# A change to a kernel

A Trainium2 kernel in Tile for eight cores. Each change is traced through the code before it is run; then its result is given, and at the end why.

## The inputs

From the reference program:

~~~python
D_MODEL = 1024
BATCH = 1
SEQ = 128
DEPTH = 1
DEC_BATCH = 1
DEC_SEQ = 1024
PAST_LEN = 128
GRID_W = 64
F_WIDTH = D_MODEL
F_GROUPS = 4
F_GROUP_W = F_WIDTH // F_GROUPS
D_INNER = 2 * D_MODEL
SSD_HEAD_DIM = 64
SSD_HEADS = D_INNER // SSD_HEAD_DIM
SSD_GROUPS = 8
D_STATE = 128
CONV_K = 3
CONV_DIM = D_INNER + 2 * SSD_GROUPS * D_STATE
CHUNK = 128
EPS = 1e-6
IN_WIDTH = 2 * F_WIDTH + D_INNER + CONV_DIM + 2 * SSD_HEADS + 2 * D_MODEL
kernel_name = "hybrid_fnet_ssd_prefix_diffusion_step"
_drawn_inputs = setup_float32
def setup_float32(seed: int = 0) -> dict:
    key = jax.random.key(0)
    ks = jax.random.split(key, 26)
    nrm = lambda k, shape, s: jax.random.normal(k, shape, jnp.float32) * s
    def dt_bias(k):
        u = jax.random.uniform(k, (DEPTH, SSD_HEADS), jnp.float32)
        dt0 = jnp.exp(u * (math.log(0.1) - math.log(0.001)) + math.log(0.001))
        return dt0 + jnp.log(-jnp.expm1(-dt0))
    st_shape = (DEC_BATCH, DEPTH, SSD_HEADS, SSD_HEAD_DIM, D_STATE)
    return {
        "x_prompt": nrm(ks[0], (BATCH, SEQ, D_MODEL), 1.0),
        "x_sample": nrm(ks[1], (DEC_BATCH, DEC_SEQ, D_MODEL), 1.0),
        "c": nrm(ks[2], (DEC_BATCH, D_MODEL), 1.0),
        "state_ssd_fwd": nrm(ks[3], st_shape, 0.05),
        "state_ssd_bwd": nrm(ks[4], st_shape, 0.05),
        "c_ctx": nrm(ks[5], (D_MODEL,), 1.0),
        "ada_w": nrm(ks[6], (DEPTH, D_MODEL, 3 * D_MODEL), 0.5 * D_MODEL ** -0.5),
        "ada_b": nrm(ks[7], (DEPTH, 3 * D_MODEL), 0.02),
        "pre_norm_w": 1.0 + nrm(ks[8], (DEPTH, D_MODEL), 0.1),
        "post_norm_w": 1.0 + nrm(ks[9], (DEPTH, D_MODEL), 0.1),
        "w_in": nrm(ks[10], (DEPTH, D_MODEL, IN_WIDTH), D_MODEL ** -0.5),
        "conv_w": nrm(ks[11], (DEPTH, CONV_K, CONV_DIM), CONV_K ** -0.5),
        "conv_b": nrm(ks[12], (DEPTH, CONV_DIM), 0.02),
        "dt_bias_fwd": dt_bias(ks[13]),
        "dt_bias_bwd": dt_bias(ks[14]),
        "a_log_fwd": jnp.log(jax.random.uniform(ks[15], (DEPTH, SSD_HEADS), jnp.float32, 1.0, 16.0)),
        "a_log_bwd": jnp.log(jax.random.uniform(ks[16], (DEPTH, SSD_HEADS), jnp.float32, 1.0, 16.0)),
        "d_skip": 1.0 + nrm(ks[17], (DEPTH, SSD_HEADS), 0.1),
        "ssd_norm_w": 1.0 + nrm(ks[18], (DEPTH, D_INNER), 0.1),
        "fnet_w": nrm(ks[19], (DEPTH, F_WIDTH, F_WIDTH), F_WIDTH ** -0.5),
        "w_branch_f": nrm(ks[20], (DEPTH, F_WIDTH, D_MODEL), F_WIDTH ** -0.5),
        "w_branch_s": nrm(ks[21], (DEPTH, D_INNER, D_MODEL), D_INNER ** -0.5),
        "w_out": nrm(ks[22], (DEPTH, D_MODEL, D_MODEL), D_MODEL ** -0.5),
    }
def setup_float32(seed=0):
    import zlib
    import numpy as np
    out = dict(_drawn_inputs(seed))
    spreads = {}
    factors = {}
    for name, (base, spread) in spreads.items():
        noise = np.random.default_rng([zlib.crc32(name.encode()), seed]).standard_normal(out[name].shape)
        drawn = base * np.exp(spread * noise) if base else spread * noise
        out[name] = __import__('jax').numpy.asarray(drawn.astype(out[name].dtype))
    for name, factor in factors.items():
        out[name] = (out[name] * factor).astype(out[name].dtype)
    return out
def setup_inputs():
    return {k: jnp.asarray(v).astype(jnp.bfloat16) for k, v in setup_float32(0).items()}
~~~

## The kernel

This version passes the check below.

~~~python
import numpy as np
import ml_dtypes
import concourse.bass as bass
from concourse import mybir
from concourse.libnrt import PhysicalAddress, get_dma_mask_from_physical, logical_to_physical_core_id
F32 = mybir.dt.float32
BF = mybir.dt.bfloat16
ACT = mybir.ActivationFunctionType
OP = mybir.AluOpType
GROUPS = [list(range(8))]
EPS = 1e-6
ENG = mybir.EngineType
def input_shard_spec():
    return {}
def _bf(a):
    return np.ascontiguousarray(a).astype(ml_dtypes.bfloat16)
def _tables():
    i = np.arange(128)
    ident = np.eye(128)
    le = (i[:, None] <= i[None, :]).astype(np.float64)
    ge = (i[:, None] >= i[None, :]).astype(np.float64)
    gt = (i[:, None] > i[None, :]).astype(np.float64)
    lt = (i[:, None] < i[None, :]).astype(np.float64)
    ones = np.ones((128, 128))
    lp = 2 * np.pi * ((i[:, None] * i[None, :]) % 128) / 128
    np_ = 1.0 / np.sqrt(128 * 256)
    consts = np.stack([ident, le, ge, gt, lt, ones, np.cos(lp) * np_, -np.sin(lp) * np_], axis=1)
    w = np.arange(256)
    cs = np.zeros((2, 256, 129))
    for h in range(2):
        k = 64 * h + np.arange(64)
        th = 2 * np.pi * ((w[:, None] * k[None, :]) % 256) / 256
        cs[h, :, 0:64] = np.cos(th)
        cs[h, :, 64] = np.cos(2 * np.pi * ((w * (128 + 64 * h)) % 256) / 256)
        cs[h, :, 65:129] = np.sin(th)
    cs8 = np.stack([cs[g % 2] for g in range(8)])
    t, u = np.arange(1024), np.arange(576)
    th = 2 * np.pi * ((4 * (t // 64)[:, None] * (u // 64)[None, :] + (t % 64)[:, None] * (u % 64)[None, :]) % 64) / 64
    n = 1.0 / 512
    tab = np.stack([np.cos(th) * n, -np.sin(th) * n])
    return _bf(consts), _bf(cs8), _bf(tab)
def kernel(tc, ins, outs):
    nc = tc.nc
    v, a, g, pe, sy = nc.vector, nc.scalar, nc.gpsimd, nc.tensor, nc.sync
    consts_np, cs_np, tab_np = _tables()
    consts_d = nc.inline_tensor(consts_np, name="k_consts")
    cs_d = nc.inline_tensor(cs_np, name="k_cs")
    tab_d = nc.inline_tensor(tab_np, name="k_tab")
    blk_d = nc.inline_tensor(np.kron(np.eye(16), np.ones((8, 8))).astype(np.float32), name="k_blk")
    pid = sy.partition_id()
    win = ins["w_in"][0].rearrange("(k p) n -> p k n", p=128)
    ncd = nc.allow_non_contiguous_dma(reason="narrow weight columns")
    with ncd, tc.sbuf_pool(name="sb", bufs=1) as sb, tc.psum_pool(name="ps", bufs=1) as ps:
        def T(shape, name, tag=None, dtype=BF, bufs=1):
            return sb.tile(list(shape), dtype, name=name, tag=tag or name, bufs=bufs)
        def mmt(dtype=F32, shape=(128, 512)):
            return ps.tile(list(shape), dtype, name="mm", tag="mm", bufs=3)
        def tpt(shape):
            return ps.tile(list(shape), BF, name="tp", tag="tp", bufs=1)
        def load_a(t, src):
            tc.keep_in_program_order(a.dma_start(out=t, in_=src))
        def load(t, src):
            tc.keep_in_program_order(sy.dma_start(out=t, in_=src))
        def gather0(bufs, pieces):
            with tc.collective(replica_groups=GROUPS, shared_outs=bufs, sems=len(pieces), alternate_barrier_sems=True) as cc:
                for arm in tc.SwitchCoreId([ENG.Pool], n=256):
                    rank = arm.logical % 8
                    base = arm.logical - rank
                    phys = [logical_to_physical_core_id(base + r, arm.node_id_4, trn_type="TRN2") for r in range(8)]
                    masks_ = [get_dma_mask_from_physical(p, phys[0]) for p in phys]
                    if rank:
                        pa = PhysicalAddress.from_phys(phys[0])
                        for i, (dst, src, _) in enumerate(pieces):
                            cc.remote_dma(dst(rank), src, remote_sem=cc.sems[i], pid=pa.pnc, routing_id=pa.rid, dma_engine_mask=masks_[rank])
                    else:
                        cc.wait_entry_barrier(synchronizes=bufs)
                        total = sum(bin(m_).count("1") for m_ in masks_[1:])
                        for i, (_, _, buf) in enumerate(pieces):
                            cc.wait_inc(cc.sems[i], total, acquire=[buf])
        cst = T([128, 8, 128], "cst")
        ident = cst[:, 0, :]
        masks = cst[:, 1:3, :]
        ones = cst[:, 5, :]
        hT = T([128, 8, 1152], "hT")
        ada_all = T([128, 8, 6], "ada_all", dtype=F32)
        s1 = T([128, 8, 2], "s1", dtype=F32)
        sh = T([128, 8, 2], "sh", dtype=F32)
        xT = T([128, 4, 1152], "xT")
        xdt = T([128, 9, 2, 256], "xdt")
        Bt = T([128, 9, 128], "Bt")
        sz = T([128, 9, 256], "sz")
        dt = T([128, 9, 8], "dt", dtype=F32)
        da = T([128, 9, 8], "da")
        ecs = T([128, 9, 8], "ecs", dtype=F32)
        cd = T([128, 9, 8], "cd", dtype=F32)
        nh = T([128, 16], "nh", dtype=F32)
        parf = T([128, 64], "parf", dtype=F32)
        v.memset(nh[:], -0.5)
        epsc = T([128, 2], "epsc", dtype=F32)
        v.memset(epsc[:, 0:1], EPS)
        v.memset(epsc[:, 1:2], 4 * EPS)
        xo = T([128, 1152], "xo", "T8")
        crow = T([16, 128], "crow")
        adw = T([128, 8, 384], "adw", "T6")
        adr = T([3, 128], "adr")
        prow = T([34, 128], "prow")
        wx = T([128, 8, 512], "wx", "W", bufs=3)
        wdt = T([128, 8, 8], "wdt")
        blk = T([128, 128], "blk", "T1x", dtype=F32)
        load_a(cst[:, 0:1, :], consts_d[:, 0:1, :])
        load_a(crow[0:8, :], ins["c"][0].rearrange("(k p) -> k p", p=128))
        load_a(crow[8:16, :], ins["c_ctx"].rearrange("(k p) -> k p", p=128))
        load_a(blk[:], blk_d[:, :])
        load(xo[:, 0:1024], ins["x_sample"][0, bass.ds(pid * 128, 128), :])
        load(xo[:, 1024:1152], ins["x_prompt"][0, bass.ds(pid * 16, 16), :].rearrange("t (j n) -> (t j) n", n=128))
        load(adw[:], ins["ada_w"][0].rearrange("(k p) n -> p k n", p=128)[:, :, bass.ds(pid * 384, 384)])
        load(adr[:], ins["ada_b"][0, bass.ds(pid * 384, 384)].rearrange("(j p) -> j p", p=128))
        load(prow[0:8, :], ins["pre_norm_w"][0].rearrange("(k p) -> k p", p=128))
        load(prow[8:16, :], ins["post_norm_w"][0].rearrange("(k p) -> k p", p=128))
        load(wx[:, :, 0:256], win[:, :, bass.ds(pid * 256 + 4096, 256)])
        hrow = T([1, 20], "hrow")
        onesr = T([1, 128], "onesr")
        v.memset(onesr[:], 1.0)
        load(prow[16:18, :], ins["ssd_norm_w"][0, bass.ds(pid * 256, 256)].rearrange("(b p) -> b p", p=128))
        cw, cb = ins["conv_w"][0], ins["conv_b"][0]
        for b in range(2):
            load(prow[18 + 3 * b:21 + 3 * b, :], cw[:, bass.ds(pid * 256 + 128 * b, 128)])
        load(prow[24:27, :], cw[:, bass.ds(pid * 128 + 2048, 128)])
        load(prow[27:30, :], cw[:, bass.ds(pid * 128 + 3072, 128)])
        load(prow[30:32, :], cb[bass.ds(pid * 256, 256)].rearrange("(b p) -> b p", p=128))
        load(prow[32:33, :], cb[bass.ds(pid * 128 + 2048, 128)].unsqueeze(0))
        load(prow[33:34, :], cb[bass.ds(pid * 128 + 3072, 128)].unsqueeze(0))
        for o, n in ((0, "dt_bias_fwd"), (4, "dt_bias_bwd"), (8, "a_log_fwd"), (12, "a_log_bwd"), (16, "d_skip")):
            load(hrow[:, o:o + 4], ins[n][:, bass.ds(pid * 4, 4)])
        ss = T([128, 3], "ss", dtype=F32)
        rs = T([128, 2], "rs", dtype=F32)
        ms = T([128, 2], "ms", dtype=F32)
        xn = T([128, 1152], "xn", "T4")
        xs = T([128, 2, 4, 144], "xs", "c1")
        xg = T([128, 4, 8, 2, 144], "xg", "A")
        raws = {}
        segs = ((0, 512, 1), (512, 512, 513), (1024, 128, 1027))
        def xbc_raw(blk):
            raw = T([128, 1156], "raw", bufs=2)
            v.memset(raw[:, 0:1], 0.0)
            v.memset(raw[:, 1025:1027], 0.0)
            v.memset(raw[:, 1155:1156], 0.0)
            raws[blk] = raw
        def xbc(blk, sg_):
            if sg_ == 0:
                xbc_raw(blk)
            lo, n, o = segs[sg_]
            m = mmt()
            for k in range(8):
                pe.matmul(m[:, 0:n], lhsT=wx[:, k, 128 * blk:128 * blk + 128], rhs=hT[:, k, lo:lo + n], start=k == 0, stop=k == 7)
            a.copy(raws[blk][:, o:o + n], m[:, 0:n])
        def warm(n):
            w = ps.tile([128, 512], F32, name="warm", tag="y", bufs=2)
            for _ in range(n):
                pe.matmul(w[:, 0:128], lhsT=ident, rhs=ident, start=True, stop=True)
        def late_params():
            tp = tpt((128, 34))
            pe.transpose(tp[:, 0:34], prow[0:34, :], ident[0:34, 0:34])
            v.tensor_copy(out=parf[:, 16:18], in_=tp[:, 16:18])
            v.tensor_scalar(out=parf[:, 18:34], in0=tp[:, 18:34], scalar1=0.5, scalar2=None, op0=OP.mult)
            m = ps.tile([128, 512], F32, name="sc", tag="y", bufs=2)
            pe.matmul(m[:, 0:20], lhsT=onesr[:], rhs=hrow[:], start=True, stop=True)
            v.tensor_copy(out=parf[:, 34:54], in_=m[:, 0:20])
        with tc.manual_schedule(engines={ENG.DVE, ENG.Activation, ENG.PE}):
            th = T([128, 16], "th", dtype=F32)
            cps = tpt((128, 16))
            pe.transpose(cps[:], crow[:], ident[0:16, 0:16])
            a.activation(th[:], cps[:], ACT.Tanh, scale=0.5)
            sc_c = T([128, 2, 8], "sc_c")
            warm(16)
            t1 = T([128, 16], "t1", dtype=F32)
            v.scalar_tensor_tensor(out=t1[:], in0=th[:], scalar=1.0, in1=cps[:], op0=OP.add, op1=OP.mult)
            v.tensor_scalar(out=sc_c[:].rearrange("p c k -> p (c k)"), in0=t1[:], scalar1=0.5, scalar2=None, op0=OP.mult)
            a.activation(ms[:, 1:2], nh[:, 0:1], ACT.Abs_reciprocal_sqrt)
            jk = T([128, 1024], "jk", "T2", bufs=3)
            a.activation(jk[:, 0:512], xo[:, 0:512], ACT.Square, accum_out=ss[:, 0:1])
            jk2 = T([128, 1024], "jk", "T2", bufs=3)
            v.tensor_tensor_reduce(out=jk2[:, 0:512], in0=xo[:, 512:1024], in1=xo[:, 512:1024], scale=1.0, scalar=0.0, op0=OP.mult, op1=OP.add, accum_out=ss[:, 1:2])
            v.tensor_tensor_reduce(out=jk2[:, 512:640], in0=xo[:, 1024:1152], in1=xo[:, 1024:1152], scale=1.0, scalar=0.0, op0=OP.mult, op1=OP.add, accum_out=ss[:, 2:3])
            pst = ps.tile([128, 1], F32, name="pst", tag="y", bufs=2)
            pe.matmul(pst[:], lhsT=blk[:], rhs=ss[:, 2:3], start=True, stop=True)
            warm(10)
            v.tensor_tensor(out=ms[:, 0:1], in0=ss[:, 0:1], in1=ss[:, 1:2], op=OP.add)
            a.activation(rs[:, 1:2], pst[:], ACT.Abs_reciprocal_sqrt, scale=1.0 / 1024, bias=epsc[:, 0:1])
            a.activation(rs[:, 0:1], ms[:, 0:1], ACT.Abs_reciprocal_sqrt, scale=1.0 / 1024, bias=epsc[:, 0:1])
            v.tensor_scalar(out=xn[:, 0:1024], in0=xo[:, 0:1024], scalar1=rs[:, 0:1], scalar2=None, op0=OP.mult)
            v.tensor_scalar(out=xn[:, 1024:1152], in0=xo[:, 1024:1152], scalar1=rs[:, 1:2], scalar2=None, op0=OP.mult)
            tx = [ps.tile([128, 512], BF, name="tx", tag=t_, bufs=1) for t_ in ("sg", "yo", "tp")]
            for k in range(8):
                pe.transpose(tx[k // 4][:, 128 * (k % 4):128 * (k % 4) + 128], xn[:, 128 * k:128 * k + 128], ident)
                if k == 3:
                    pe.transpose(tx[2][:, 0:128], xn[:, 1024:1152], ident)
                    v.tensor_copy(out=xs[:, 0, :, 0:128], in_=tx[0][:].rearrange("p (k c) -> p k c", k=4))
                    a.copy(xs[:, :, :, 128:144].rearrange("p h k c -> p (h k) c"), tx[2][:, 0:128].rearrange("p (t j) -> p j t", j=8))
            a.copy(xs[:, 1, :, 0:128], tx[1][:].rearrange("p (k c) -> p k c", k=4))
            ap_ = mmt()
            for j in range(3):
                for k in range(8):
                    pe.matmul(ap_[:, 2 * j:2 * j + 2], lhsT=adw[:, k, 128 * j:128 * j + 128], rhs=sc_c[:, :, k], start=k == 0, stop=k == 7)
            tp = tpt((128, 20))
            pe.transpose(tp[:, 0:3], adr[:], ident[0:3, 0:3])
            pe.transpose(tp[:, 4:20], prow[0:16, :], ident[0:16, 0:16])
            adb = T([128, 3], "adb", dtype=F32)
            v.tensor_copy(out=adb[:], in_=tp[:, 0:3])
            ada = T([128, 3, 2], "ada", dtype=F32)
            v.tensor_tensor(out=ada[:], in0=ap_[:, 0:6].rearrange("p (j c) -> p j c", j=3), in1=adb[:].unsqueeze(2).broadcast_to([128, 3, 2]), op=OP.add)
            v.tensor_copy(out=parf[:, 0:16], in_=tp[:, 4:20])
            xgv = [xg[:, q_].rearrange("p r k c -> p r (k c)") for q_ in range(4)]
            xsv = [xs[:, q_ // 2, 2 * (q_ % 2):2 * (q_ % 2) + 2, :].rearrange("p k c -> p (k c)") for q_ in range(4)]
            with tc.collective(replica_groups=GROUPS, shared_outs=[xgv[0], ada_all[:]] + xgv[1:], sems=5) as cc:
                parts = [(xgv[0], xsv[0]), (ada_all[:], ada[:].rearrange("p j c -> p (j c)"))] + list(zip(xgv[1:], xsv[1:]))
                incs = [cc.remote_dma_broadcast_einops(o_, i_, remote_sem=cc.sems[n_], repeat="R p f -> S p R f") for n_, (o_, i_) in enumerate(parts)]
                for n_, (o_, _) in enumerate(parts):
                    cc.wait_inc(cc.sems[n_], incs[n_], acquire=[o_])
            tc.keep_in_program_order(g.tensor_copy(out=wx[:, 0, 256:262], in_=ada[:].rearrange("p j c -> p (j c)")))
            load(wx[:, :, 256:384], win[:, :, bass.ds(pid * 128 + 6144, 128)])
            load(wdt[:, :, 0:4], win[:, :, bass.ds(pid * 4 + 8192, 4)])
            load(wdt[:, :, 4:8], win[:, :, bass.ds(pid * 4 + 8224, 4)])
            load(cst[:, 1:8, :], consts_d[:, 1:8, :])
            load(wx[:, :, 384:512], win[:, :, bass.ds(pid * 128 + 7168, 128)])
            adv = ada_all[:].rearrange("p r (j c) -> p (r j) c", c=2)
            v.tensor_copy(out=sh[:], in_=adv[:, 0:8, :])
            v.scalar_tensor_tensor(out=s1[:], in0=adv[:, 8:16, :], scalar=1.0, in1=parf[:, 0:8].unsqueeze(2).broadcast_to([128, 8, 2]), op0=OP.add, op1=OP.mult)
            warm(24)
            xbc_raw(0)
            xbc_raw(1)
            mp_ = ps.tile([128, 512], F32, name="yo", tag="yo", bufs=1)
            acc = [(b, lo, n, o, m[:, c0:c0 + n]) for b, lo, n, o, m, c0 in
                   [(b, *segs[s_], mmt() if 2 * b + s_ < 3 else ps.tile([128, 512], F32, name="sg", tag="sg", bufs=1), 0) for b in range(2) for s_ in range(2)]
                   + [(b, *segs[2], mp_, 128 * b) for b in range(2)]]
            for q_ in range(4):
                for k in range(2 * q_, 2 * q_ + 2):
                    v.tensor_scalar(out=hT[:, k, 0:1024].rearrange("p (r c) -> p r c", r=8), in0=xg[:, q_, :, k % 2, 0:128], scalar1=s1[:, k, 0:1], scalar2=sh[:, k, 0:1], op0=OP.mult, op1=OP.add)
                    a.activation(hT[:, k, 1024:1152].rearrange("p (r c) -> p r c", r=8), xg[:, q_, :, k % 2, 128:144], ACT.Identity, scale=s1[:, k, 1:2], bias=sh[:, k, 1:2])
                for b, lo, n, o, m in acc:
                    for k in range(2 * q_, 2 * q_ + 2):
                        pe.matmul(m, lhsT=wx[:, k, 128 * b:128 * b + 128], rhs=hT[:, k, lo:lo + n], start=k == 0 and (lo < 1024 or b == 0), stop=k == 7 and (lo < 1024 or b == 1))
            for b, lo, n, o, m in acc:
                a.copy(raws[b][:, o:o + n], m)
            late_params()
        wz = T([128, 8, 256], "wz", "T4")
        load(wz[:], win[:, :, bass.ds(pid * 256 + 2048, 256)])
        wu = T([128, 8, 256], "wu", "T4a")
        load(wu[:], win[:, :, bass.ds((pid // 2) * 256, 256)])
        cs = T([128, 2, 129], "cs")
        load(cs[:], cs_d[bass.ds(pid, 1), :, :].rearrange("o (b p) n -> p (o b) n", p=128))
        st_in = T([128, 2, 2, 128], "st_in", "st")
        for d, n in enumerate(("state_ssd_fwd", "state_ssd_bwd")):
            load(st_in[:, d], ins[n][0, 0].rearrange("h p n -> (h p) n")[bass.ds(pid * 256, 256), :].rearrange("(b p) n -> p b n", p=128))
        tab = T([128, 2, 8, 576], "tab", "A")
        for j in range(2):
            load(tab[:, j], tab_d[j].rearrange("(k p) n -> p k n", p=128))
        wg = T([128, 8, 384], "wg")
        for j, o in enumerate((1024, 8256, 9280)):
            load(wg[:, :, 128 * j:128 * j + 128], win[:, :, bass.ds(pid * 128 + o, 128)])
        fw = T([128, 8, 1024], "fw", "W", bufs=3)
        fsrc = ins["fnet_w"][0].rearrange("(q k) n -> k q n", k=256)
        fdst = fw[:].rearrange("p (q h) n -> p q h n", h=2)
        for h in range(2):
            load(fdst[0:64, :, h, :], fsrc[64 * h:64 * h + 64])
            load(fdst[64:65, :, h, :], fsrc[128 + 64 * h:129 + 64 * h])
            load(fdst[65:128, :, h, :], fsrc[193 - 64 * h:256 - 64 * h])
        def big(name, src, tag="W", bufs=3):
            w = T([128, 8, 1024], name, tag, bufs=bufs)
            load(w[:], src.rearrange("(k p) n -> p k n", p=128))
            return w
        wbf = big("wbf", ins["w_branch_f"][0])
        wbs0 = big("wbs0", ins["w_branch_s"][0, 0:1024, :])
        dp = ps.tile([128, 9, 8], F32, name="sc", tag="y", bufs=2)
        for t in range(9):
            for k in range(8):
                pe.matmul(dp[:, t, :], lhsT=hT[:, k, 128 * t:128 * t + 128], rhs=wdt[:, k, :], start=k == 0, stop=k == 7)
        dr = T([128, 9, 8], "dr", dtype=F32)
        v.tensor_tensor(out=dr[:], in0=dp[:], in1=parf[:, 34:42].unsqueeze(1).broadcast_to([128, 9, 8]), op=OP.add)
        a.activation(dt[:], dr[:], ACT.Softplus)
        ea = T([128, 8], "ea", dtype=F32)
        a.activation(ea[:], parf[:, 42:50], ACT.Exp)
        v.scalar_tensor_tensor(out=da[:], in0=dt[:], scalar=-1.0, in1=ea[:].unsqueeze(1).broadcast_to([128, 9, 8]), op0=OP.mult, op1=OP.mult)
        cp = ps.tile([128, 5, 72], F32, name="sc", tag="y", bufs=2)
        daf = da[:].rearrange("p c h -> p (c h)")
        for j, lm in enumerate((1, 2, 5, 3, 4)):
            pe.matmul(cp[:, j, :], lhsT=cst[:, lm, :], rhs=daf, start=True, stop=True)
        cpv = cp[:].rearrange("p j (c h) -> p j c h", h=8)
        edc = T([128, 9, 8], "edc", dtype=F32)
        a.activation(ecs[:, :, 0:4], cpv[:, 0, :, 0:4], ACT.Exp)
        a.activation(ecs[:, :, 4:8], cpv[:, 1, :, 4:8], ACT.Exp)
        a.activation(cd[:], cpv[:, 2], ACT.Exp)
        a.activation(edc[:, :, 0:4], cpv[:, 3, :, 0:4], ACT.Exp)
        a.activation(edc[:, :, 4:8], cpv[:, 4, :, 4:8], ACT.Exp)
        E = T([128, 9, 4, 128], "E")
        masks4 = T([128, 2, 128, 4], "masks4", "T1x")
        tc.keep_in_program_order(g.tensor_copy(out=masks4[:], in_=masks.unsqueeze(3).broadcast_to([128, 2, 128, 4])))
        for i, c in enumerate((8, 0, 7, 1, 6, 2, 5, 3, 4)):
            rh = T([128, 2, 128, 4], "rh", "T2", bufs=3)
            (g if i in (3, 6, 8) else v).tensor_tensor(
                out=rh[:], in0=masks4[:],
                in1=da[:, c, :].rearrange("p (d r) -> p d r", d=2).unsqueeze(2).broadcast_to([128, 2, 128, 4]), op=OP.mult)
            sg = ps.tile([128, 512], F32, name="sg", tag=("sg", "yo")[i % 2], bufs=1)
            pe.matmul(sg[:], lhsT=cst[:, 3, :], rhs=rh[:, 0].rearrange("p l r -> p (l r)"), start=True, stop=False)
            pe.matmul(sg[:], lhsT=cst[:, 4, :], rhs=rh[:, 1].rearrange("p l r -> p (l r)"), start=False, stop=True)
            a.activation(E[:, c].rearrange("p r l -> p l r"), sg[:].rearrange("p (l r) -> p l r", r=4), ACT.Exp)
        wcols = ((18, 19, 20), (21, 22, 23), (24, 25, 26), (27, 28, 29))
        for blk, sg_ in ((0, -1), (1, -1), (2, 0), (2, 1), (2, 2), (3, 0), (3, 1), (3, 2)):
            if sg_ >= 0:
                xbc(blk, sg_)
            raw = raws[blk]
            if sg_ in (0, 1):
                continue
            w0, w1, w2 = wcols[blk]
            c1 = T([128, 1154], "c1")
            v.tensor_scalar(out=c1[:], in0=raw[:, 0:1154], scalar1=parf[:, w0:w0 + 1], scalar2=parf[:, 30 + blk:31 + blk], op0=OP.mult, op1=OP.add)
            c2 = T([128, 1154], "c2")
            v.scalar_tensor_tensor(out=c2[:], in0=raw[:, 1:1155], scalar=parf[:, w1:w1 + 1], in1=c1[:], op0=OP.mult, op1=OP.add)
            c3 = T([128, 1154], "c3")
            v.scalar_tensor_tensor(out=c3[:], in0=raw[:, 2:1156], scalar=parf[:, w2:w2 + 1], in1=c2[:], op0=OP.mult, op1=OP.add)
            ct = T([128, 1154], "ct", "c1")
            a.activation(ct[:], c3[:], ACT.Tanh)
            for p0, q0, n in ((0, 0, 1024), (1026, 1024, 128)):
                v.scalar_tensor_tensor(out=xT[:, blk, q0:q0 + n], in0=ct[:, p0:p0 + n], scalar=1.0, in1=c3[:, p0:p0 + n], op0=OP.add, op1=OP.mult)
        wuT = T([128, 2, 1024], "wuT", "T4b")
        for b in range(2):
            tp = ps.tile([128, 8, 128], BF, name="tp", tag=("tp", "yo")[b], bufs=1)
            for k in range(8):
                pe.transpose(tp[:, k, :], wu[:, k, 128 * b:128 * b + 128], ident)
            a.copy(wuT[:, b, :], tp[:].rearrange("p k n -> p (k n)"))
        def z_unit(t2):
            nt = 2 if t2 < 4 else 1
            m = mmt()
            for tt in range(nt):
                t = 2 * t2 + tt
                for k in range(8):
                    pe.matmul(m[:, 256 * tt:256 * tt + 256], lhsT=hT[:, k, 128 * t:128 * t + 128], rhs=wz[:, k, :], start=k == 0, stop=k == 7)
            a.copy(sz[:, 2 * t2:2 * t2 + nt, :].rearrange("p t n -> p (t n)"), m[:, 0:256 * nt])
        z_unit(4)
        z_unit(0)
        WF = T([128, 8, 129], "WF")
        for k0, n in ((0, 3), (3, 3), (6, 2)):
            m = mmt()
            for k in range(k0, k0 + n):
                o = 129 * (k - k0)
                for b in range(2):
                    pe.matmul(m[:, o:o + 129], lhsT=wuT[:, b, 128 * k:128 * k + 128], rhs=cs[:, b, :], start=b == 0, stop=b == 1)
            v.tensor_copy(out=WF[:, k0:k0 + n, :], in_=m[:, 0:129 * n].rearrange("p (k n) -> p k n", k=n))
        for t2 in (1, 2, 3):
            z_unit(t2)
        s0 = T([128, 2, 256], "s0")
        tp = tpt((128, 4, 128))
        for d in range(2):
            for b in range(2):
                pe.transpose(tp[:, 2 * d + b, :], st_in[:, d, b, :], ident)
        a.copy(s0[:].rearrange("p d n -> p (d n)"), tp[:].rearrange("p b n -> p (b n)"))
        CS = T([128, 2, 8, 256], "CS", "T8")
        dD = T([128, 2, 128], "dD")
        for b in range(2):
            v.tensor_tensor(out=dD[:, b, :].rearrange("p (r q) -> p r q", r=2), in0=ident.rearrange("p (r q) -> p r q", r=2),
                            in1=parf[:, 50 + 2 * b:52 + 2 * b].unsqueeze(2).broadcast_to([128, 2, 64]), op=OP.mult)
        stt = T([128, 4, 128], "stt", "st")
        def heads(ap):
            return ap.rearrange("p d (r q) -> p d r q", r=4)
        def bc64(ap):
            return ap.rearrange("p (d r) -> p d r", d=2).unsqueeze(3).broadcast_to([128, 2, 4, 64])
        lA = T([128, 9, 128], "lA")
        lB = T([128, 9, 128], "lB")
        def ab_unit(t0):
            m = mmt()
            for t in range(t0, t0 + 3):
                o = 129 * (t - t0)
                for k in range(8):
                    pe.matmul(m[:, o:o + 129], lhsT=hT[:, k, 128 * t:128 * t + 128], rhs=WF[:, k, :], start=k == 0, stop=k == 7)
            mv = m[:, 0:387].rearrange("p (t n) -> p t n", t=3)
            ts_ = slice(t0, t0 + 3)
            a.copy(lA[:, ts_, 0:65], mv[:, :, 0:65])
            a.copy(lA[:, ts_, 65:128], mv[:, :, 63:0:-1])
            a.copy(lB[:, ts_, 0:64], mv[:, :, 65:129])
            a.activation(lB[:, ts_, 64:65], mv[:, :, 65:66], ACT.Copy, scale=-1.0)
            a.activation(lB[:, ts_, 65:128], mv[:, :, 128:65:-1], ACT.Copy, scale=-1.0)
        for i, c in enumerate((8, 0, 7, 1, 6, 2, 5, 3, 4)):
            tp = tpt((128, 3, 128)) if i % 2 else ps.tile([128, 3, 128], BF, name="sg", tag="sg", bufs=1)
            for b in range(3):
                pe.transpose(tp[:, b, :], xT[:, b, 128 * c:128 * c + 128], ident)
            xv = tp[:, 0:2, :].rearrange("p b (r q) -> p (b r) q", r=2)
            v.tensor_tensor(out=heads(xdt[:, c]), in0=xv.unsqueeze(1).broadcast_to([128, 2, 4, 64]), in1=bc64(dt[:, c, :]), op=OP.mult)
            a.copy(Bt[:, c, :], tp[:, 2, :])
            xw = T([128, 2, 256], "xw", bufs=2)
            g.tensor_tensor(out=heads(xw[:]), in0=heads(xdt[:, c]), in1=bc64(edc[:, c, :]), op=OP.mult)
            st = ps.tile([128, 512], F32, name="yo", tag="yo", bufs=1)
            if c < 8:
                pe.matmul(st[:], lhsT=Bt[:, c, :], rhs=xw[:].rearrange("p d n -> p (d n)"), start=True, stop=True)
                a.copy(CS[:].rearrange("p d c n -> p (d c) n")[:, c:16 - c:15 - 2 * c, :], st[:].rearrange("p (d n) -> p d n", d=2))
            else:
                for d in range(2):
                    for b in range(2):
                        pe.matmul(st[:, 256 * d + 128 * b:256 * d + 128 * b + 128], lhsT=xw[:, d, 128 * b:128 * b + 128], rhs=Bt[:, c, :], start=True, stop=True)
                a.copy(stt[:].rearrange("p b n -> p (b n)"), st[:])
            if i in (3, 5, 7):
                ab_unit((i - 3) // 2 * 3)
        szf = sz[:].rearrange("p t n -> p (t n)")
        uno = T([128, 1], "uno", dtype=F32)
        v.tensor_scalar(out=uno[:], in0=CS[:, 1, 3, 0:1], scalar1=0.0, scalar2=1.0, op0=OP.mult, op1=OP.add)
        a.activation(szf, szf, ACT.Silu, scale=uno[:])
        cdx = T([128, 2, 8, 4], "cdx", dtype=F32)
        v.tensor_copy(out=cdx[:, 0], in_=cd[:, 0:8, 0:4])
        v.tensor_copy(out=cdx[:, 1], in_=cd[:, 7::-1, 4:8])
        for j in range(7):
            prev = s0[:] if j == 0 else CS[:, :, j - 1, :]
            tm = T([128, 2, 256], "tm", bufs=1)
            v.tensor_tensor(out=heads(tm[:]), in0=heads(prev), in1=cdx[:, :, j, :].unsqueeze(3).broadcast_to([128, 2, 4, 64]), op=OP.mult)
            v.tensor_tensor(out=CS[:, :, j, :], in0=tm[:], in1=CS[:, :, j, :], op=OP.add)
        f_s = T([128, 8, 144], "f_s", "c1")
        f_r = T([128, 8, 144], "f_r", "c2")
        m = mmt()
        pe.matmul(m[:, 0:128], lhsT=lA[:, 8, :], rhs=cst[:, 6, :], start=True, stop=False)
        pe.matmul(m[:, 0:128], lhsT=lB[:, 8, :], rhs=cst[:, 7, :], start=False, stop=True)
        for t in range(8):
            pe.matmul(m[:, 128:192], lhsT=lA[:, t, :], rhs=tab[:, 0, t, 512:576], start=t == 0, stop=False)
            pe.matmul(m[:, 128:192], lhsT=lB[:, t, :], rhs=tab[:, 1, t, 512:576], start=False, stop=t == 7)
        a.copy(f_s[:, :, 128:144], m[:, 0:128].rearrange("p (s t) -> p s t", s=8))
        a.copy(f_s[:, 0, 0:64], m[:, 128:192])
        mq, mp = mmt(), mmt()
        for t in range(8):
            pe.matmul(mq[:], lhsT=lB[:, t, :], rhs=tab[:, 1, t, 0:512], start=t == 0, stop=t == 7)
        for t in range(8):
            pe.matmul(mp[:], lhsT=lA[:, t, :], rhs=tab[:, 0, t, 0:512], start=t == 0, stop=t == 7)
        q = T([128, 8, 64], "q", "T2", dtype=F32, bufs=3)
        a.copy(q[:].rearrange("p r c -> p (r c)"), mq[:])
        mpr = mp[:].rearrange("p (r c) -> p r c", c=64)
        v.tensor_tensor(out=f_s[:, :, 64:128], in0=mpr, in1=q[:], op=OP.add)
        for co, ci in ((slice(1, 64), slice(63, 0, -1)), (slice(0, 1), slice(0, 1))):
            v.tensor_tensor(out=f_s[:, 1:8, co], in0=mpr[:, 7:0:-1, ci], in1=q[:, 7:0:-1, ci], op=OP.subtract)
        with tc.collective(replica_groups=GROUPS, shared_outs=[f_r[:]], sems=1) as cc:
            inc = cc.remote_dma_broadcast_einops(f_r[:], f_s[:], remote_sem=cc.sems[0], rearrange="R p S c -> S p R c")
            cc.wait_inc(cc.sems[0], inc, acquire=[f_r[:]])
        wbs1 = big("wbs1", ins["w_branch_s"][0, 1024:2048, :], "A", 1)
        g_s = T([128, 3, 8, 144], "g_s", "T6")
        g_r = T([128, 3, 8, 144], "g_r")
        def gate_unit(j, parts=((0, 512), (512, 512), (1024, 128))):
            for lo, n in parts:
                m = mmt()
                for k in range(8):
                    pe.matmul(m[:, 0:n], lhsT=wg[:, k, 128 * j:128 * j + 128], rhs=hT[:, k, lo:lo + n], start=k == 0, stop=k == 7)
                if lo < 1024:
                    dst = g_s[:, j, :, 0:64] if lo else g_s[:, j, :, 64:128]
                    mv = m[:].rearrange("p (s c) -> p s c", s=8)
                else:
                    dst = g_s[:, j, :, 128:144]
                    mv = m[:, 0:n].rearrange("p (s t) -> p s t", s=8)
                a.activation(dst, mv, ACT.Silu if j == 0 else ACT.Tanh, scale=1.0 if j == 0 else 0.5)
        def exchange(pairs):
            with tc.collective(replica_groups=GROUPS, shared_outs=[o_ for o_, _ in pairs], sems=len(pairs)) as cc:
                incs = [cc.remote_dma_broadcast_einops(o_, i_, remote_sem=cc.sems[n_], rearrange="R p S c -> S p R c") for n_, (o_, i_) in enumerate(pairs)]
                for n_, (o_, _) in enumerate(pairs):
                    cc.wait_inc(cc.sems[n_], incs[n_], acquire=[o_])
        NB = ((0, 3), (3, 3), (6, 2))
        def proj(ws, rhs, evac):
            nk = len(rhs)
            for n0, cnt in NB:
                m = mmt()
                for i in range(cnt):
                    n = n0 + i
                    for k in range(nk):
                        pe.matmul(m[:, 144 * i:144 * i + 144], lhsT=ws(k)[:, 128 * n:128 * n + 128], rhs=rhs[k], start=k == 0, stop=k == nk - 1)
                evac(n0, cnt, m[:, 0:144 * cnt].rearrange("p (n t) -> p n t", n=cnt))
        f1 = T([128, 8, 144], "f1", "c3")
        mf = T([128, 8, 144], "mf", "c1")
        wref = {}
        def fnet_unit():
            proj(lambda k: fw[:, k], [f_r[:, k, :] for k in range(8)],
                 lambda n0, cnt, m: v.tensor_tensor(out=f1[:, n0:n0 + cnt, :], in0=m, in1=g_r[:, 0, n0:n0 + cnt, :], op=OP.mult))
            wref["wo"] = big("wo", ins["w_out"][0])
        def branch_unit():
            proj(lambda k: wbf[:, k], [f1[:, k, :] for k in range(8)],
                 lambda n0, cnt, m: v.scalar_tensor_tensor(out=mf[:, n0:n0 + cnt, :], in0=g_r[:, 1, n0:n0 + cnt, :], scalar=1.0, in1=m, op0=OP.add, op1=OP.mult))
        gpT = T([128, 8, 2], "gpT")
        v.tensor_tensor(out=gpT[:], in0=adv[:, 16:24, :], in1=parf[:, 8:16].unsqueeze(2).broadcast_to([128, 8, 2]), op=OP.mult)
        gpy = T([128, 2304], "gpy", "T4b")
        gp = gpy[:, 0:1024].rearrange("p (c n) -> p c n", c=2)
        m = mmt()
        for c_ in range(2):
            for k in range(2):
                for j in range(4):
                    o = 256 * (1 - c_) + 128 * k
                    pe.matmul(m[32 * j:32 * j + 32, o:o + 128], lhsT=gpT[:, 2 * j + k, c_:c_ + 1].broadcast_to([128, 32]), rhs=ident, start=True, stop=True, tile_position=(0, 32 * j))
        a.copy(gp[:, 1, :], m[:])
        for c_ in range(1):
            m = mmt()
            for k in range(4):
                for hf in range(2):
                    pe.matmul(m[64 * hf:64 * hf + 64, 128 * k:128 * k + 128], lhsT=gpT[:, 4 * hf + k, c_:c_ + 1].broadcast_to([128, 64]), rhs=ident, start=True, stop=True)
            a.copy(gp[:, c_, :], m[:])
        fold = T([128, 2, 128], "fold", dtype=F32)
        for h in range(2):
            v.tensor_tensor(out=fold[:, 0, 64 * h:64 * h + 64], in0=ident[:, 0:64], in1=ident[:, 64:128], op=OP.add)
        for h in range(4):
            v.tensor_tensor(out=fold[:, 1, 32 * h:32 * h + 32], in0=fold[:, 0, 0:32], in1=fold[:, 0, 32:64], op=OP.add)
        xown = T([128, 3, 512], "xown", "T1x")
        v.memset(xown[:, 2, :], 0.0)
        for hf in range(2):
            cl = slice(512 * hf, 512 * hf + 512)
            load(xown[64 * hf:64 * hf + 64, 0, :], ins["x_sample"][0, bass.ds(pid * 64, 64), cl])
        for j in range(4):
            load(xown[32 * j:32 * j + 32, 1, :].rearrange("p (b n) -> p b n", b=2),
                 ins["x_sample"][0, bass.ds(pid * 64 + 512, 64), 256 * j:256 * j + 256].rearrange("(b p) n -> p b n", b=2))
        mt = [T([128, 8, 96], "mtA", "lA"), T([128, 8, 64], "mtB", "lB")]
        v.memset(mt[0][:, :, 80:96], 0.0)
        def branch_s(i):
            N, o, step = ((80, 64, 4), (64, 0, 8))[i]
            for n0 in range(0, 8, step):
                m = mmt()
                for n in range(n0, n0 + step):
                    for k in range(16):
                        pe.matmul(m[:, N * (n - n0):N * (n - n0) + N], lhsT=(wbs0 if k < 8 else wbs1)[:, k % 8, 128 * n:128 * n + 128],
                                  rhs=y_r[i][:, k // 2, k % 2, :], start=k == 0, stop=k == 15)
                t_ = T([128, step, N], "mst", "T1", bufs=2)
                v.scalar_tensor_tensor(out=t_[:], in0=g_r[:, 2, n0:n0 + step, o:o + N], scalar=1.0, in1=m[:, 0:N * step].rearrange("p (n t) -> p n t", n=step), op0=OP.add, op1=OP.mult)
                v.tensor_tensor(out=mt[i][:, n0:n0 + step, 0:N], in0=t_[:], in1=mf[:, n0:n0 + step, o:o + N], op=OP.add)
        for j in range(4):
            load(xown[32 * j:32 * j + 16, 2, 0:256], ins["x_prompt"][0, bass.ds(pid * 16, 16), 256 * j:256 * j + 256])
        y_s = [gpy[:, 1024:2304].rearrange("p (s b t) -> p s b t", s=8, b=2), T([128, 8, 2, 64], "y_sB", "T4a")]
        y_r = [T([128, 8, 2, 80], "y_rA"), T([128, 8, 2, 64], "y_rB", "T4")]
        def yv(i):
            return tuple(t_[i][:].rearrange("p r j c -> p r (j c)") for t_ in (y_r, y_s))
        yss = T([128, 9], "yss", dtype=F32)
        yms = T([128, 9], "yms", dtype=F32)
        yrs = T([128, 9], "yrs", dtype=F32)
        def rest():
            gate_unit(0, ((512, 512),))
            for j in range(1, 3):
                gate_unit(j)
            exchange([(g_r[:, j], g_s[:, j]) for j in range(3)] + [yv(0), yv(1)])
            fnet_unit()
            branch_unit()
            branch_s(0)
        units = {7: [rest]}
        for c in (8, 3, 4, 2, 5, 1, 6, 0, 7):
            cs_ = slice(128 * c, 128 * c + 128)
            yb = ps.tile([128, 384], F32, name="y", tag="y", bufs=2)
            yp, scp = yb[:, 0:256], yb[:, 256:384]
            pe.matmul(scp, lhsT=xT[:, 2, cs_], rhs=xT[:, 3, cs_], start=True, stop=True)
            SF = T([128, 2, 128], "SF", bufs=2)
            v.tensor_tensor(out=SF[:], in0=scp.unsqueeze(1).broadcast_to([128, 2, 128]), in1=masks, op=OP.mult)
            G = T([128, 2, 4, 128], "G", "raw", bufs=2)
            v.tensor_tensor(out=G[:], in0=SF[:].unsqueeze(2).broadcast_to([128, 2, 4, 128]), in1=E[:, c].unsqueeze(1).broadcast_to([128, 2, 4, 128]), op=OP.mult)
            for b in range(2):
                pe.matmul(yp[:, 128 * b:128 * b + 128], lhsT=xT[:, b, cs_], rhs=dD[:, b, :], start=b == 0, stop=False)
            for d in range(2):
                for r in range(4):
                    pe.matmul(yp[:, 64 * r:64 * r + 64], lhsT=G[:, d, r, :], rhs=xdt[:, c, d, 64 * r:64 * r + 64], start=False, stop=(c == 8 and d == 1 and r == 3))
            if c < 8:
                yo = ps.tile([128, 512], F32, name="yo", tag="yo" if c % 2 else "sg", bufs=1)
                pe.matmul(yo[:, 0:256], lhsT=xT[:, 3, cs_], rhs=s0[:, 0, :] if c == 0 else CS[:, 0, c - 1, :], start=True, stop=True)
                pe.matmul(yo[:, 256:512], lhsT=xT[:, 3, cs_], rhs=s0[:, 1, :] if c == 7 else CS[:, 1, 6 - c, :], start=True, stop=True)
                ty = T([128, 2, 256], "ty", bufs=2)
                v.tensor_tensor(out=ty[:].rearrange("p d (r q) -> p (d r) q", r=4), in0=yo[:].rearrange("p (h q) -> p h q", h=8),
                                in1=ecs[:, c, :].unsqueeze(2).broadcast_to([128, 8, 64]), op=OP.mult)
                pe.matmul(yp, lhsT=ident, rhs=ty[:, 0, :], start=False, stop=False)
                pe.matmul(yp, lhsT=ident, rhs=ty[:, 1, :], start=False, stop=True)
            yz = T([128, 256], "yz", bufs=2)
            v.tensor_tensor(out=yz[:], in0=yp, in1=sz[:, c, :], op=OP.mult)
            yj = T([128, 256], "yj", "T1", bufs=2)
            a.activation(yj[:], yz[:], ACT.Square, accum_out=yss[:, c:c + 1])
            v.tensor_scalar(out=yms[:, c:c + 1], in0=yss[:, c:c + 1], scalar1=1.0 / 256, scalar2=EPS, op0=OP.mult, op1=OP.add)
            g.tensor_tensor(out=yrs[:, c:c + 1], in0=yms[:, c:c + 1], in1=nh[:, 0:1], op=OP.pow)
            yn = T([128, 256], "yn", bufs=2)
            v.tensor_scalar(out=yn[:], in0=yz[:], scalar1=yrs[:, c:c + 1], scalar2=None, op0=OP.mult)
            if c in (0, 7):
                gate_unit(0, ((0, 512),) if c else ((1024, 128),))
            tp = tpt((128, 2, 128))
            for b in range(2):
                pe.transpose(tp[:, b, :], yn[:, 128 * b:128 * b + 128], ident)
            for b in range(2):
                ysc = parf[:, 16 + b:17 + b]
                if c == 8:
                    a.activation(y_s[0][:, :, b, 64:80], tp[:, b, :].rearrange("p (s t) -> p s t", s=8), ACT.Copy, scale=ysc)
                else:
                    i_, s_ = c // 4, 2 * (c % 4)
                    a.activation(y_s[i_][:, s_:s_ + 2, b, 0:64], tp[:, b, :].rearrange("p (s t) -> p s t", s=2), ACT.Copy, scale=ysc)
            if c in units:
                for u_ in units[c]:
                    u_()
        one = T([128, 1], "one", dtype=F32)
        v.tensor_scalar(out=one[:], in0=mf[:, 7, 0:1], scalar1=0.0, scalar2=1.0, op0=OP.mult, op1=OP.add)
        stl = T([128, 4, 128], "stl", "xw", bufs=2)
        a.activation(stl[:], stt[:], ACT.Copy, scale=one[:])
        sd = nc.dram_tensor("s_gather", [8, 128, 512], BF)
        gather0([sd[:, :, :]], [(lambda r: sd[r], stl[:].rearrange("p b n -> p (b n)"), sd[:, :, :])])
        with tc.If(pid == 0):
            for d in range(2):
                for b in range(2):
                    so = outs[2 + d][0, 0].rearrange("(R b r) p n -> b R (r p) n", R=8, b=2)[b]
                    sy.dma_start(out=so[0], in_=stl[:, 2 * d + b, :])
                    sy.dma_start(out=so[1:8], in_=sd[1:8, :, 128 * (2 * d + b):128 * (2 * d + b) + 128])
        oss = T([128, 4, 3], "oss", dtype=F32)
        wo = wref["wo"]
        OUT = ((0, 0, 64, 0, slice(0, 512), 0), (0, 64, 32, 1, slice(0, 256), 2), (1, 0, 32, 2, slice(0, 256), 1), (1, 32, 32, 2, slice(256, 512), 1))
        def out_tokens(i):
            mi, t0, P, gi, cl, oi = OUT[i]
            W_ = 8 * P
            m = mmt()
            for k in range(8):
                for j in range(128 // P):
                    pe.matmul(m[P * j:P * j + P, 0:W_], lhsT=mt[mi][:, k, t0:t0 + P], rhs=wo[:, k, W_ * j:W_ * j + W_], start=k == 0, stop=k == 7, tile_position=(0, P * j))
            oj = T([128, 512], "oj", "ty", bufs=2)
            a.activation(oj[:, 0:W_], m[:, 0:W_], ACT.Square, accum_out=oss[:, i, 0:1])
            mg = T([128, 512], "mg", "T1", bufs=2)
            v.tensor_tensor(out=mg[:, 0:W_], in0=m[:, 0:W_], in1=gpy[:, (0, 512, 768)[gi]:(0, 512, 768)[gi] + W_], op=OP.mult)
            tot = ps.tile([128, 1], F32, name="tot", tag="sg", bufs=1)
            pe.matmul(tot[:], lhsT=fold[:, P == 32, :], rhs=oss[:, i, 0:1], start=True, stop=True)
            a.activation(oss[:, i, 2:3], tot[:], ACT.Abs_reciprocal_sqrt, scale=1.0 / 1024, bias=epsc[:, 1:2])
            v.scalar_tensor_tensor(out=ob[oi][:, 0, cl], in0=mg[:, 0:W_], scalar=oss[:, i, 2:3], in1=xown[:, oi, cl], op0=OP.mult, op1=OP.add)
        def finish():
            pieces = []
            for _, _, _, _, cl, oi in OUT:
                buf = ob[oi]
                pieces.append(((lambda r, buf=buf, cl=cl: buf[:, r, cl]), buf[:, 0, cl], buf[:, 1:8, cl]))
            gather0([p_[2] for p_ in pieces], pieces)
            half = outs[1][0, 512:1024].rearrange("(g b t) n -> b t g n", g=8, b=2)
            dsts = (outs[1][0, 0:512].rearrange("(g t) n -> t g n", g=8), outs[0][0].rearrange("(g t) n -> t g n", g=8), half[0], half[1])
            with tc.If(pid == 0):
                for (_, _, P, _, cl, oi), dst in zip(OUT, dsts):
                    W_, n = 8 * P, dst.shape[0]
                    for j in range(128 // P):
                        sy.dma_start(out=dst[:, :, W_ * j:W_ * j + W_], in_=ob[oi][P * j:P * j + n, :, cl])
        ob = [T([128, 8, 512], "obA", "hT"), T([128, 8, 512], "obB", "W", bufs=3), T([128, 8, 256], "obP", "E")]
        out_tokens(0)
        branch_s(1)
        for i in range(1, 4):
            out_tokens(i)
        finish()
~~~

## The check

Each version is built for the chip and then run in the instruction-level simulator with its race detector on. The run must end, and the outputs must be finite and agree with the reference within bounds. A version can fail by a data race, a semaphore race, a deadlock, NaN or inf, wrong values, a read of memory that it has not written, or a refusal by the build. The simulator fills memory that was never written with NaN and refuses most reads of bytes that still belong to an earlier tile. Tile gives a tile its slot at its first write; tiles of one tag take their slots in the order in which the code first writes them, while other ready work may be reordered; a deadlock over slots is found when the kernel is built.

## Change 1, to the kernel above

~~~diff
--- before.py
+++ after.py
@@ -297,7 +297,7 @@
         tc.keep_in_program_order(g.tensor_copy(out=masks4[:], in_=masks.unsqueeze(3).broadcast_to([128, 2, 128, 4])))
         for i, c in enumerate((8, 0, 7, 1, 6, 2, 5, 3, 4)):
             rh = T([128, 2, 128, 4], "rh", "T2", bufs=3)
-            (g if i in (3, 6, 8) else v).tensor_tensor(
+            (g if i in (4, 7) else v).tensor_tensor(
                 out=rh[:], in0=masks4[:],
                 in1=da[:, c, :].rearrange("p (d r) -> p d r", d=2).unsqueeze(2).broadcast_to([128, 2, 128, 4]), op=OP.mult)
             sg = ps.tile([128, 512], F32, name="sg", tag=("sg", "yo")[i % 2], bufs=1)
@@ -525,7 +525,6 @@
         def yv(i):
             return tuple(t_[i][:].rearrange("p r j c -> p r (j c)") for t_ in (y_r, y_s))
         yss = T([128, 9], "yss", dtype=F32)
-        yms = T([128, 9], "yms", dtype=F32)
         yrs = T([128, 9], "yrs", dtype=F32)
         def rest():
             gate_unit(0, ((512, 512),))
@@ -557,14 +556,13 @@
                 ty = T([128, 2, 256], "ty", bufs=2)
                 v.tensor_tensor(out=ty[:].rearrange("p d (r q) -> p (d r) q", r=4), in0=yo[:].rearrange("p (h q) -> p h q", h=8),
                                 in1=ecs[:, c, :].unsqueeze(2).broadcast_to([128, 8, 64]), op=OP.mult)
-                pe.matmul(yp, lhsT=ident, rhs=ty[:, 0, :], start=False, stop=False)
-                pe.matmul(yp, lhsT=ident, rhs=ty[:, 1, :], start=False, stop=True)
+                v.tensor_tensor(out=ty[:, 0, :], in0=ty[:, 0, :], in1=ty[:, 1, :], op=OP.add)
+                pe.matmul(yp, lhsT=ident, rhs=ty[:, 0, :], start=False, stop=True)
             yz = T([128, 256], "yz", bufs=2)
             v.tensor_tensor(out=yz[:], in0=yp, in1=sz[:, c, :], op=OP.mult)
             yj = T([128, 256], "yj", "T1", bufs=2)
-            a.activation(yj[:], yz[:], ACT.Square, accum_out=yss[:, c:c + 1])
-            v.tensor_scalar(out=yms[:, c:c + 1], in0=yss[:, c:c + 1], scalar1=1.0 / 256, scalar2=EPS, op0=OP.mult, op1=OP.add)
-            g.tensor_tensor(out=yrs[:, c:c + 1], in0=yms[:, c:c + 1], in1=nh[:, 0:1], op=OP.pow)
+            a.activation(yj[:], yz[:], ACT.Square, scale=1.0 / 16, accum_out=yss[:, c:c + 1])
+            g.tensor_scalar(out=yrs[:, c:c + 1], in0=yss[:, c:c + 1], scalar1=EPS, scalar2=-0.5, op0=OP.add, op1=OP.pow)
             yn = T([128, 256], "yn", bufs=2)
             v.tensor_scalar(out=yn[:], in0=yz[:], scalar1=yrs[:, c:c + 1], scalar2=None, op0=OP.mult)
             if c in (0, 7):
~~~

### Trace

1. The hunks in order.
 - Hunk 1: in the E loop, the mask product `rh` moves to `g` for i in (4, 7) instead of (3, 6, 8). Tag "T2" with bufs=3; operands `masks4`, `da`.
 - Hunk 2: the tile `yms` [128, 9] F32 is removed.
 - Hunk 3a: two identity matmuls of `ty[:, 0]` and `ty[:, 1]` become an in-place DVE add into `ty[:, 0]` and one matmul with stop=True.
 - Hunk 3b: Square gets scale 1/16; the DVE `tensor_scalar` and the Pool `tensor_tensor` pow become one Pool `tensor_scalar` with add then pow, reading `yss` and writing `yrs`.

2. Hunk 1, trips. i=0 (c=8) on v, i=4 (c=6) on g, i=7 (c=3) on g, i=8 (c=4) on v. `rh` is SBUF BF [128,2,128,4], 2048 bytes per partition. `masks4` is SBUF, written by `g.tensor_copy(out=masks4[:]...)` before the loop; `da` is SBUF, written by DVE. Pool touches no PSUM here. The instruction form is the one Pool already ran at i=3 with other c.

3. Does the slot rotation change? "T2" has three slots: i=4 takes the slot of i=1, whose readers are the two `sg` matmuls of i=1. First writes stay in code order within the tag, and the releases wait on PE matmuls that need `rh`, `cst` and the `sg`/`yo` banks. The bank is freed by `a.activation(E[:, c]...)`. No cycle arises: for a slot, trips 4 and 7 wait only on earlier trips. The in-order Pool work just ahead of i=4 is the `masks4` copy, which every trip needs anyway. Closed by the same-tag order and backward-only waits.

4. Does Pool read `masks4`, written by Pool, across cores? Both are on partitions 0..127 with the same partition ownership, core k on 16k..16k+15, so each core reads its own bytes; Tile also tracks the dependency. Closed.

5. Hunk 2: does any line still name `yms`? Its only readers were the removed `tensor_scalar` and the removed Pool pow. `nh` is still used by `a.activation(ms[:, 1:2], nh[:, 0:1], ...)`. SBUF shrinks. Closed.

6. Hunk 3a, aliasing. `out=ty[:, 0, :], in0=ty[:, 0, :], in1=ty[:, 1, :]`: all BF, SBUF, [128,256], starting at partition 0, so no quadrant mismatch. Output and in0 coincide exactly; a tensor_tensor has no 2-port mode, and element i is read before it is written. The RAW on the preceding multiply (same engine) gets a semaphore from Tile. Is in-place legal? `v.tensor_tensor(out=CS[:, :, j, :], in0=tm[:], in1=CS[:, :, j, :]...)` is an exact alias of the same kind.

7. Is a bf16 add a precision fault? The sum of two bf16 terms is rounded once more, a relative 2^-9, before the fp32 accumulation. The two parts were already rounded to bf16, and `yz` rounds the result to bf16 afterwards. The effect is comparable to existing roundings. Does a builder check on low precision strike? That does not concern this add; a bf16 elementwise add is used for CS and `mt`. Closed.

8. PSUM group `yp`: start at `b == 0`, then G matmuls with stop only for c == 8, then for c<8 the single matmul with stop=True. Its start=False output covers all 256 columns. For b=1 the first write lands on columns 128:256, whose bits the start of b=0 cleared over the bank. But `scp` in the same bank (columns 256:384) was started earlier and has data only, already finished; the clear leaves data. Unchanged. The group closes once over all columns. For c=8 the branch is skipped. Closed.

9. Hunk 3b arithmetic. Square computes (yz/16)^2 = yz^2/256; the accumulator sums 256 columns, giving the mean. Then (mean + EPS)^-0.5, equal to the old `yss/256 + EPS` raised to `nh` = -0.5. The scale 1/16 is an immediate, exact. `yj` is junk output. Values agree.

10. Is the Pool `tensor_scalar` with two immediates legal? Input `yss[:, c:c+1]` and output `yrs[:, c:c+1]` are F32 SBUF [128,1]; Pool reads no PSUM. Pow already ran on Pool as a tensor_tensor op; the Trainium skill does not say whether Pool's tensor_scalar form takes `pow`, a remaining risk. Op order is (x + EPS) then ^ -0.5, the intended order.

11. Who writes `yss[:, c]`? ACT's `accum_out=yss[:, c:c + 1]`, read now by Pool rather than DVE; Tile emits the ACT→Pool wait. The `yrs` reader on DVE waits on Pool as before. The removed DVE step held no other dependency. All nine columns are written before being read, since each trip writes its own c.

12. Does `ty` gain a slot problem? bufs=2, shared later by `oj` (1024 bytes, tag "ty"). The writers are DVE, the last reader is PE; the add sits between and depends only on DVE. No cycle. `ty[:, 1]` is released after the add.

13. No fault found. The riskiest new access is the in-place add on `ty[:, 0, :]`, closed by the exact overlap and Tile's dependency; the residual doubt is the Pool `tensor_scalar` with `OP.pow`. The forecast is that the version passes.

Verdict before the run: it passes the check (chance of passing: 88 in 100).

### Result

The version was refused by the build.

~~~text
AssertionError: tensor_scalar on nc.gpsimd: op0=add and op1=pow must each be one of bypass, add, subtract, mult, max, min, is_equal, is_gt, is_ge, is_le, is_lt, the Pool engine's TENSOR_SCALAR op set (neuron-cc: NCC_IXCG966 "Instruction engine check failed (Pool)"; a bit-vector op pair is a Vector-engine-only form there, NCC_IBIR766). not_equal and the bit-vector ops run on nc.vector.tensor_scalar; divide, pow, mod and abs_max on neither engine's tensor_scalar
~~~

## Trying a fix

Step 10 left exactly this open. The message refuses op1=pow, from `g.tensor_scalar(out=yrs[:, c:c + 1], ...)`; op0=add is in its set. No other printed Pool `tensor_scalar` exists. The power needs the `g.tensor_tensor` form with `nh`, which the passing kernel built, after a Pool add of EPS.

~~~diff
--- before.py
+++ after.py
@@ -563,5 +563,6 @@
             yj = T([128, 256], "yj", "T1", bufs=2)
             a.activation(yj[:], yz[:], ACT.Square, scale=1.0 / 16, accum_out=yss[:, c:c + 1])
-            g.tensor_scalar(out=yrs[:, c:c + 1], in0=yss[:, c:c + 1], scalar1=EPS, scalar2=-0.5, op0=OP.add, op1=OP.pow)
+            g.tensor_scalar(out=yrs[:, c:c + 1], in0=yss[:, c:c + 1], scalar1=EPS, scalar2=None, op0=OP.add)
+            g.tensor_tensor(out=yrs[:, c:c + 1], in0=yrs[:, c:c + 1], in1=nh[:, 0:1], op=OP.pow)
             yn = T([128, 256], "yn", bufs=2)
             v.tensor_scalar(out=yn[:], in0=yz[:], scalar1=yrs[:, c:c + 1], scalar2=None, op0=OP.mult)
~~~

The scalar form now carries only add, and pow returns to the form that built before with `nh` at -0.5. The new access is a Pool read of `yrs[:, c:c + 1]` just written by Pool: same partitions, same core, exact overlap, and Tile tracks the dependency. No tile or DVE step comes back. What remains is a hidden second refusal, or an order fault from the changed Pool and `ty` work; both look unlikely. Chance of passing: 88 in 100.

The patched version passed the check.

The run confirms that the build takes the add alone and the power as a Pool `tensor_tensor`; it was not run on a chip. The patch cures the fault. It gives up the single Pool instruction that the change wanted, but keeps the 1/16 scale and leaves out `yms` and the DVE `tensor_scalar` that wrote it. The add could instead stand on `nc.vector`. The `rh` and `ty` hunks passed together with this one.

## Why change 1 failed

The rule that decides comes from the message: an engine's `tensor_scalar` has its own op set, and `pow` is in neither engine's, so moving the line unchanged to `nc.vector` would not help. Before the change the exponent was a tensor operand, filled by `v.memset(nh[:], -0.5)`, and the `tensor_scalar` ahead of it used only mult and add. The arithmetic was not at fault.

On a chip. The build refuses this version, so no program exists and nothing reaches a chip.

The trace in hindsight. Step 10 raised the right question and left it as "a remaining risk", with "Pow already ran on Pool as a tensor_tensor op" as its support. Step 13 then ranked the in-place `ty` add as the riskiest access and forecast a pass. An op accepted in one instruction form was in effect taken as acceptable in another.

The printed code pointed the other way. The passing kernel keeps a whole tile `nh` of -0.5, and spends a DVE `tensor_scalar` plus a Pool `tensor_tensor` on a [128, 1] column, where, once the 1/256 is folded into the Square, one two-immediate instruction would do if it were legal. Every `tensor_scalar` in that kernel uses only mult and add. That is evidence of a restriction, though not the restriction's full list.

Three slips did not decide the result. Step 5 calls the removed `tensor_scalar` a reader of `yms`, but it was the writer; only the Pool pow read the tile. Step 12 says `ty[:, 1]` is released after the add, but Tile releases a tile as a whole after all its accessors, so `ty` is held until the matmul has read `ty[:, 0, :]`. Step 7 puts the extra rounding at a relative 2^-9, but a bf16 value has 8 significant bits, so rounding to nearest can err by up to 2^-8; its comparison with the existing bf16 roundings still holds. Steps 8 and 9 hold: the b=0 start clears the bits of the `scp` columns too, harmless because nothing accumulates there afterwards, and the scale of 1/16 gives the mean square. The conclusions on the `rh` move and the `ty` add agree with the patched version, which keeps both and passed.

To carry over. When a change puts an op into a `tensor_scalar`, for example by folding a tensor-operand op into it, check that op against the op set of that instruction on that engine; `pow` accepted in a Pool `tensor_tensor` does not make it legal in `tensor_scalar`.
